# A change to a kernel

A Trainium2 kernel in Tile. Each change is traced through the code before it is run; then its result is given, and at the end why.

## The inputs

From the reference program:

~~~python
D_MODEL = 2048
BATCH = 1
SEQ = 256
DEPTH = 1
HG_HEADS = 8
HG_KDIM = 128
HG_VDIM = 128
HG_QF = HG_HEADS * HG_KDIM
HG_WIDTH = HG_HEADS * HG_VDIM
HG_CHUNK = 64
AT_HEADS = 16
AT_KV_HEADS = 2
AT_HEAD_DIM = 64
AT_GROUP = AT_HEADS // AT_KV_HEADS
AT_WIDTH = AT_HEADS * AT_HEAD_DIM
AT_KV_WIDTH = AT_KV_HEADS * AT_HEAD_DIM
WINDOW = 128
BLOCK = 128
D_FF = 4 * D_MODEL
EPS = 1e-6
SPLIT_SIZES = (HG_QF, HG_QF, HG_WIDTH, HG_WIDTH, AT_WIDTH, AT_KV_WIDTH, AT_KV_WIDTH, D_MODEL, D_MODEL)
D_IN = sum(SPLIT_SIZES)
kernel_name = "hybrid_hgrn2_swa_sink_gated"
_drawn_inputs = setup_inputs
def setup_inputs(seed: int = 0) -> dict:
    key = jax.random.key(seed)
    ks = jax.random.split(key, 14)
    f32 = jnp.float32
    L = DEPTH
    return {
        "x": jax.random.normal(ks[0], (BATCH, SEQ, D_MODEL), f32),
        "norm_mix": 1.0 + 0.1 * jax.random.normal(ks[1], (L, D_MODEL), f32),
        "w_in": jax.random.normal(ks[2], (L, D_MODEL, D_IN), f32) * D_MODEL ** -0.5,
        "lb_logits": 0.5 * jax.random.normal(ks[3], (L, HG_QF), f32),
        "hg_norm": 1.0 + 0.1 * jax.random.normal(ks[4], (L, HG_VDIM), f32),
        "q_norm": 1.0 + 0.1 * jax.random.normal(ks[5], (L, AT_HEAD_DIM), f32),
        "k_norm": 1.0 + 0.1 * jax.random.normal(ks[6], (L, AT_HEAD_DIM), f32),
        "sinks": 0.5 * jax.random.normal(ks[7], (L, AT_HEADS), f32),
        "w_hg_out": jax.random.normal(ks[8], (L, HG_WIDTH, D_MODEL), f32) * HG_WIDTH ** -0.5,
        "w_at_out": jax.random.normal(ks[9], (L, AT_WIDTH, D_MODEL), f32) * AT_WIDTH ** -0.5,
        "w_out": jax.random.normal(ks[10], (L, D_MODEL, D_MODEL), f32) * D_MODEL ** -0.5,
        "norm_ffn": 1.0 + 0.1 * jax.random.normal(ks[11], (L, D_MODEL), f32),
        "w_up": jax.random.normal(ks[12], (L, D_MODEL, D_FF), f32) * D_MODEL ** -0.5,
        "w_down": jax.random.normal(ks[13], (L, D_FF, D_MODEL), f32) * (0.5 * D_FF ** -0.5),
    }
def setup_inputs(seed=0):
    import zlib
    import numpy as np
    out = dict(_drawn_inputs(seed))
    spreads = {}
    factors = {'q_norm': 3.847, 'k_norm': 3.766, 'sinks': 36.931}
    for name, (base, spread) in spreads.items():
        noise = np.random.default_rng([zlib.crc32(name.encode()), seed]).standard_normal(out[name].shape)
        drawn = base * np.exp(spread * noise) if base else spread * noise
        out[name] = __import__('jax').numpy.asarray(drawn.astype(out[name].dtype))
    for name, factor in factors.items():
        out[name] = (out[name] * factor).astype(out[name].dtype)
    return out
~~~

## The kernel

This version passes the check below. Parts that the changes do not touch are left out, as marked.

~~~python
import math
from contextlib import ExitStack
import numpy as np
import concourse.bass as bass
import concourse.tile as tile
from concourse import mybir
from concourse._compat import with_exitstack
F32 = mybir.dt.float32
F32R = mybir.dt.float32r
I32 = mybir.dt.int32
AF = mybir.ActivationFunctionType
ALU = mybir.AluOpType
AX = mybir.AxisListType
PSUM = bass.MemoryType.PSUM
P = 128
T = 256
D = 2048
KT = D // P
EPS = 1e-6
HG_HEADS = 8
AT_HEADS = 16
CHUNK = 64
D_FF = 8192
LN2 = math.log(2.0)
N_IN = 74
N_UP = D_FF // P
N_DOWN = 2 * KT * 2
C_ID, C_DIST, C_MASK = 0, 128, 512
R_D, R_ONES, R_BLK = 0, 384, 512
C_W = 640
P_NM, P_NF, P_LB, P_HGN, P_QN, P_KN, P_SINK = 0, 16, 32, 40, 41, 42, 43
P_W = 59
@with_exitstack
def trunk_kernel(
    ctx: ExitStack,
    tc: tile.TileContext,
    x: bass.AP,
    par: bass.AP,
    cst: bass.AP,
    csr: bass.AP,
    w_in: bass.AP,
    w_mix: bass.AP,
# ... lines 43 to 46 left out
):
    nc = tc.nc
    ctx.enter_context(tc.manual_schedule())
    base = ctx.enter_context(tc.tile_pool(name="base", bufs=1))
    raws = ctx.enter_context(tc.tile_pool(name="raws", bufs=4))
    split = ctx.enter_context(tc.tile_pool(name="split", bufs=4))
    ev = ctx.enter_context(tc.tile_pool(name="ev", bufs=2))
    psm = ctx.enter_context(tc.tile_pool(name="psm", bufs=4, space=PSUM))
    pss = ctx.enter_context(tc.tile_pool(name="pss", bufs=4, space=PSUM))
# ... lines 56 to 64 left out
    S_MIX = N_IN
    S_OUT = S_MIX + KT
    S_FF = S_OUT + KT
    S_END = len(chunks)
    AHEAD = 3
    N_START = 4
    START_LEAD = 4
    params = base.tile([P, P_W], F32, name="params")
    consts = base.tile([P, C_W], F32, name="consts")
    cr = base.tile([P, C_W], F32R, name="cr")
    rstd = base.tile([P, T], F32, name="rstd")
    lb = base.tile([P, HG_HEADS], F32, name="lb")
    omlb = base.tile([P, HG_HEADS], F32, name="omlb")
    kn8 = base.tile([P, 1], F32, name="kn8")
    ident = consts[:, C_ID : C_ID + P]
    cum = cr[:, R_D : R_D + 384]
    ones = cr[:, R_ONES : R_ONES + P]
    blk64 = cr[:, R_BLK : R_BLK + P]
    dist = consts[:, C_DIST : C_DIST + 384]
    mask = consts[:, C_MASK : C_MASK + P].bitcast(I32)
    hgn = params[:, P_HGN : P_HGN + 1]
    qng = params[:, P_QN : P_QN + 1]
    kng = params[:, P_KN : P_KN + 1]
    raw_of, hi_of, lo_of = {}, {}, {}
    def load(i):
        if i < S_END:
            raw_of[i] = raws.tile([P, KT, P], F32, tag="raw", name=f"raw{i}")
            nc.sync.dma_start(raw_of[i], chunks[i])
    def split_hi(h):
        i, q = divmod(h, 2)
        if N_START <= i < S_END:
            hi = hi_of[h] = split.tile([P, 8, P], F32R, tag="hi", bufs=4, name=f"hi{h}")
            nc.scalar.copy(hi, raw_of[i][:, 8 * q : 8 * q + 8, :])
    def split_lo(h):
        i, q = divmod(h, 2)
        if N_START <= i < S_END:
            lo = lo_of[h] = split.tile([P, 8, P], F32R, tag="lo", bufs=3, name=f"lo{h}")
            nc.vector.tensor_sub(lo, raw_of[i][:, 8 * q : 8 * q + 8, :], hi_of[h].bitcast(F32))
    def split_act(dst, src, slot_hi=0, slot_lo=1, eng=None):
        if eng is None:
            nc.scalar.copy(dst[..., slot_hi, :], src)
        else:
            eng.tensor_copy(dst[..., slot_hi, :], src)
        nc.vector.tensor_sub(dst[..., slot_lo, :], src, dst[..., slot_hi, :].bitcast(F32))
    def mm_part(ps, act, k0, hi, lo, first, last):
        n = hi.shape[1]
        for k in range(n):
            nc.tensor.matmul(
                ps,
                lhsT=hi[:, k, :],
                rhs=act[:, k0 + k, :, :].rearrange("p a t -> p (a t)"),
                start=(first and k == 0),
                stop=False,
            )
            nc.tensor.matmul(
                ps[:, T : 2 * T],
                lhsT=lo[:, k, :],
                rhs=act[:, k0 + k, 0, :],
                start=False,
                stop=(last and k == n - 1),
            )
    def psum_main(i):
        return psm.tile([P, 2 * T], F32, tag="mm", name=f"mm{i}")
    def psum_side(n):
        return pss.tile([P, 512], F32, tag="sd", name=n)
    def total(ps, n):
        t = ev.tile([P, T], F32, tag="t", name=f"t{n}")
        s = ev.tile([P, T], F32, tag="s", bufs=3, name=f"s{n}")
        nc.scalar.copy(t, ps[:, T : 2 * T])
        nc.vector.tensor_add(s, ps[:, 0:T], t)
        return s
    def mean_eps(ps, n, v):
        nc.vector.tensor_scalar(v, ps, 1.0 / n, EPS, ALU.mult, ALU.add)
        return v
    def rsqrt_start(v, new, name):
        r, t = new(f"r_{name}"), new(f"t_{name}")
        nc.scalar.activation(r, v, AF.Ln)
        nc.scalar.activation(r, r, AF.Exp, scale=-0.5)
        nc.scalar.activation(t, r, AF.Square)
        return v, r, t
    def rsqrt_finish(v, r, t):
        nc.vector.scalar_tensor_tensor(t, t, -0.5, v, ALU.mult, ALU.mult)
        nc.vector.scalar_tensor_tensor(r, t, 1.5, r, ALU.add, ALU.mult)
        return r
    pools = {}
    def open_pool(name, bufs):
        st = ExitStack()
        pools[name] = (st, st.enter_context(tc.tile_pool(name=name, bufs=bufs)))
        return pools[name][1]
    def close_pool(name):
        pools.pop(name)[0].close()
    pe_side, post = {}, {}
    def at_pe(s, f):
        pe_side.setdefault(s, []).append(f)
    def at_post(s, f):
        post.setdefault(s, []).append(f)
    acts = {}
    def new_act(key, tag):
        acts[key] = base.tile([P, KT, 2, T], F32R, tag=tag, name=key)
        return acts[key]
    hT = new_act("hT", "A")
    xs = base.tile([P, KT, 2, T], F32, tag="C", name="xs")
    xv = xs[:, :, 0, :]
    sqv = xs[:, :, 1, :]
    nc.scalar.preload_act_table(AF.Sqrt)
    nc.sync.dma_start(params, par)
    ap_pool = open_pool("aq", 1)
    aqz = ap_pool.tile([P, 8, T], F32, name="aqz")
    akz = ap_pool.tile([P, T], F32, name="akz")
    avz = ap_pool.tile([P, T], F32, name="avz")
    avt = ap_pool.tile([P, 2, P], F32, name="avt")
    start = open_pool("start", 6)
    cr0 = start.tile([P, C_W], F32, bufs=1, name="cr0")
    raw0 = [start.tile([P, KT, P], F32, bufs=1, name=f"raw{i}") for i in range(N_START)]
    def load_x(lo, hi):
        nc.sync.dma_start(xv[:, lo:hi, :], x[:, lo:hi, :])
    def load_w(i, q):
        nc.sync.dma_start(raw0[i][:, 4 * q : 4 * q + 4, :], chunks[i][:, 4 * q : 4 * q + 4, :])
    load_x(0, 2)
    load_w(0, 0)
    load_x(2, 4)
    for i in range(1, N_START):
        load_w(i, 0)
    for q in range(1, 4):
        load_x(4 * q, 4 * q + 4)
        for i in range(N_START):
            load_w(i, q)
        if q == 1:
            nc.sync.dma_start(cr0, csr)
            nc.sync.dma_start(consts, cst)
    for i in range(N_START, N_START + AHEAD):
        load(i)
    def x_part(lo, hi):
        for k in range(lo, hi):
            g = params[:, P_NM + k : P_NM + k + 1]
            nc.scalar.activation(hT[:, k, 0, :], xv[:, k, :], AF.Copy, scale=g)
            nc.vector.scalar_tensor_tensor(
                hT[:, k, 1, :], xv[:, k, :], g, hT[:, k, 0, :].bitcast(F32), ALU.mult, ALU.subtract
            )
        nc.gpsimd.tensor_mul(sqv[:, lo:hi, :], xv[:, lo:hi, :], xv[:, lo:hi, :])
    units = [(i, q) for q in range(4) for i in range(N_START)]
    start_w = {}
    def start_split(n):
        if n >= len(units):
            return
        i, q = units[n]
        if i == 0 and q > 0:
            x_part(4 * q, 4 * q + 4)
            nc.gpsimd.tensor_add(sqv[:, 0:4, :], sqv[:, 0:4, :], sqv[:, 4 * q : 4 * q + 4, :])
        src = raw0[i][:, 4 * q : 4 * q + 4, :]
        hi = start.tile([P, 4, P], F32R, tag="shi", name=f"shi{n}")
        lo = start.tile([P, 4, P], F32R, tag="slo", name=f"slo{n}")
        nc.scalar.copy(hi, src)
        nc.vector.tensor_sub(lo, src, hi.bitcast(F32))
        start_w[n] = hi, lo
    x_part(0, 2)
    start_split(0)
    x_part(2, 4)
    for n in range(1, START_LEAD):
        start_split(n)
    def fold_squares():
        for n in (2, 1):
            nc.gpsimd.tensor_add(sqv[:, 0:n, :], sqv[:, 0:n, :], sqv[:, n : 2 * n, :])
    def setup_small():
        nc.vector.tensor_copy(cr, cr0)
        nc.vector.tensor_scalar(kn8, kng, 0.125, None, ALU.mult)
        logit = params[:, P_LB : P_LB + HG_HEADS]
        nc.vector.tensor_sub(lb, logit, logit)
        nc.scalar.activation(lb, lb, AF.Exp)
        nc.vector.reciprocal(omlb, lb)
        nc.vector.tensor_mul(lb, lb, omlb)
        nc.vector.tensor_sub(lb, lb, lb)
        nc.vector.tensor_scalar(omlb, lb, -1.0, 1.0, ALU.mult, ALU.add)
    def sums(ps, lhsT, hi, lo):
        nc.tensor.matmul(ps, lhsT=lhsT, rhs=hi, start=True, stop=False)
        nc.tensor.matmul(ps, lhsT=lhsT, rhs=lo, start=False, stop=True)
    def rstd_tile(src, name):
        box = {}
        def parts():
            box["p"] = ev.tile([P, 2, T], F32R, tag="q", bufs=1, name=f"q_{name}")
            split_act(box["p"], src())
        def pe():
            box["ps"] = psum_side(f"ms_{name}")
            sums(box["ps"][:, 0:T], ones, box["p"][:, 0, :], box["p"][:, 1, :])
        def fin():
            v = ev.tile([P, T], F32, tag="t", name=f"v_{name}")
            r = ev.tile([P, T], F32, tag="s", bufs=3, name=f"r_{name}")
            nc.vector.tensor_scalar(v, box["ps"][:, 0:T], 1.0 / D, EPS, ALU.mult, ALU.add)
            nc.scalar.activation(r, v, AF.Sqrt)
            nc.vector.reciprocal(rstd, r)
            nc.vector.tensor_mul(r, rstd, rstd)
            nc.vector.tensor_mul(r, r, v)
            nc.vector.tensor_scalar(r, r, -0.5, 1.5, ALU.mult, ALU.add)
            nc.vector.tensor_mul(rstd, rstd, r)
        return parts, pe, fin
    parts, pe, fin = rstd_tile(lambda: sqv[:, 0, :], "1")
    at_post(4, setup_small)
    at_post(6, fold_squares)
    at_post(7, parts)
    at_pe(7, pe)
    at_post(8, fin)
    evac = {}
    def evac_z(ps, n, dst):
        s = total(ps, n)
        nc.gpsimd.tensor_mul(dst, s, rstd)
    hg = {}
    def to_hgrn():
        close_pool("start")
        hg["pool"] = hp = open_pool("hg", 1)
        hg["aT"] = [hp.tile([P, 4, P], F32, name=f"aT{i}") for i in range(2)]
        for t in hg["aT"]:
            nc.gpsimd.memset(t, 0.0)
    def group(g):
        b = 8 * g
        H = (2 * g, 2 * g + 1)
        st = {}
        def g2(n):
            return hg["pool"].tile([P, 2, T], F32, tag="g2", bufs=9, name=f"{n}_{g}")
        def g2r(n):
            return hg["pool"].tile([P, 4, P], F32R, tag="g2", bufs=9, name=f"{n}_{g}")
        def zt():
            if "z" not in st:
                st["z"] = hg["pool"].tile([P, 6, T], F32, tag="z", bufs=2, name=f"z_{g}")
            return st["z"]
        def vt():
            if "vT" not in st:
                st["vT"] = hg["pool"].tile([P, 2, T], F32, tag="vT", name=f"vT_{g}")
            return st["vT"]
# ... lines 293 to 296 left out
        def post_sig():
            z = zt()
            sg = st["sg"] = hg["pool"].tile([P, 4, T], F32, tag="sg", name=f"sg_{g}")
            nc.scalar.activation(z[:, 0:2, :], z[:, 0:2, :], AF.Sigmoid)
            nc.scalar.activation(sg, z[:, 2:6, :], AF.Sigmoid)
        def post_fg():
            z = zt()
            for i, h in enumerate(H):
                nc.vector.tensor_scalar(
                    z[:, i, :], z[:, i, :], omlb[:, h : h + 1], lb[:, h : h + 1], ALU.mult, ALU.add
                )
            small = st["small"] = hg["pool"].tile([P, 2, T], I32, tag="g2", bufs=9, name=f"small_{g}")
            nc.vector.tensor_scalar(small, z[:, 0:2, :], 2.0**-60, None, ALU.is_lt)
        def post_ln():
            fg = zt()[:, 0:2, :]
            lf, lfb = g2("lf"), g2("lfb")
            nc.scalar.activation(lfb, fg, AF.Ln, scale=2.0**62)
            nc.scalar.activation(lf, fg, AF.Ln)
            nc.scalar.preload_act_table_set("natural_log_exp_and_others")
            st.update(lf=lf, lfb=lfb)
        def post_guard():
            z = zt()
            nc.gpsimd.tensor_scalar(st["lfb"], st["lfb"], -62.0 * LN2, None, ALU.add)
            kf = st["kf"] = g2("kf")
            nc.gpsimd.tensor_scalar(kf, z[:, 0:2, :], -1.0, 1.0, ALU.mult, ALU.add)
            nc.gpsimd.tensor_mul(z[:, 2:6, :], z[:, 2:6, :], st["sg"])
        def post_pick():
            nc.vector.copy_predicated(st["lf"], st["small"], st["lfb"])
        def pe7():
            ps = psum_side(f"lfT_{g}")
            for t in range(2):
                for i in range(2):
                    nc.tensor.transpose(
                        ps[:, (2 * t + i) * P : (2 * t + i + 1) * P], st["lf"][:, i, t * P : (t + 1) * P], ident
                    )
            st["ps7"] = ps
        def post7():
            hi, lo = g2r("lfh"), g2r("lfl")
            ps = st["ps7"].rearrange("p (a b) -> p a b", a=4)
            nc.scalar.copy(hi, ps)
            nc.vector.tensor_sub(lo, ps, hi.bitcast(F32))
            st.update(lfh=hi, lfl=lo)
        def pe8():
            st["ps8"] = {}
            for t in range(2):
                for i in range(2):
                    ps = psum_side(f"cum_{g}_{t}{i}")
                    for n, w in enumerate((st["lfh"], st["lfl"])):
                        nc.tensor.matmul(
                            ps[:, 0:384], lhsT=w[:, 2 * t + i, :], rhs=cum, start=(n == 0), stop=(n == 1)
                        )
                    st["ps8"][t, i] = ps
        def post8(t):
            e, en = st["e"], st["en"]
            for i in range(2):
                ps = st["ps8"][t, i]
                nc.scalar.activation(e[:, i, t, :], ps[:, 0:384], AF.Exp)
                nc.scalar.activation(en[:, i, t * P : (t + 1) * P], ps[:, 0:P], AF.Exp, scale=-1.0)
        def post8a():
            st["e"] = hg["pool"].tile([P, 2, 2, 384], F32, tag="e", name=f"e_{g}")
            st["en"] = g2("en")
            post8(0)
        def post8b():
            post8(1)
        def pe9():
            ps = psum_side(f"vtr_{g}")
            for t in range(2):
                for i in range(2):
                    nc.tensor.transpose(
                        ps[:, (2 * t + i) * P : (2 * t + i + 1) * P], st["vT"][:, i, t * P : (t + 1) * P], ident
                    )
            st["ps9"] = ps
        def post9():
            e, z, kf = st["e"], zt(), st["kf"]
            qq = hg["pool"].tile([P, 2, 2, 2, P], F32, tag="qq", name=f"qq_{g}")
            kk, ks = g2("kk"), g2("ks")
            vtok = g2("vtok")
            for i in range(2):
                qf = z[:, 2 + i, :].rearrange("p (t c) -> p t c", t=2).unsqueeze(2).broadcast_to([P, 2, 2, P])
                nc.vector.tensor_mul(qq[:, i], e[:, i, :, 0:256].rearrange("p t (a c) -> p t a c", a=2), qf)
            nc.gpsimd.tensor_mul(
                ks.rearrange("p i (t c) -> p i t c", t=2),
                e[:, :, :, 256:384],
                kf.rearrange("p i (t c) -> p i t c", t=2),
            )
            nc.vector.tensor_mul(kk, kf, st["en"])
            nc.scalar.copy(vtok.rearrange("p i t -> p (i t)"), st["ps9"])
            st.update(qq=qq, kk=kk, ks=ks, vtok=vtok.rearrange("p i (t c) -> p (i t) c", t=2))
        def pe10():
            psk = psum_side(f"kst_{g}")
            psa = psum_side(f"a_{g}")
            for t in range(2):
                for i in range(2):
                    n = 2 * t + i
                    nc.tensor.matmul(
                        psa[:, n * P : (n + 1) * P],
                        lhsT=st["kk"][:, i, t * P : (t + 1) * P],
                        rhs=st["qq"][:, i, t, 0, :],
                        start=True,
                        stop=True,
                    )
                    nc.tensor.transpose(psk[:, n * P : (n + 1) * P], st["ks"][:, i, t * P : (t + 1) * P], ident)
            st.update(psk=psk, psa=psa)
        def post10():
            aT = hg["aT"][g % 2]
            kst = g2("kst").rearrange("p i (t c) -> p (i t) c", t=2)
            nc.scalar.copy(kst, st["psk"].rearrange("p (n c) -> p n c", n=4))
            nc.vector.copy_predicated(
                aT, mask.unsqueeze(1).broadcast_to([P, 4, P]), st["psa"].rearrange("p (n c) -> p n c", n=4)
            )
            st.update(aT=aT, kst=kst)
        def pe11():
            even, odd = psum_side(f"kv0_{g}"), psum_side(f"kv1_{g}")
            kv = {}
            for c in (0, 2, 1):
                r = slice((c % 2) * CHUNK, (c % 2) * CHUNK + CHUNK)
                for i in range(2):
                    n = 2 * (c // 2) + i
                    kv[i, c] = odd[:, i * P : (i + 1) * P] if c == 1 else even[:, n * P : (n + 1) * P]
                    nc.tensor.matmul(
                        kv[i, c], lhsT=st["kst"][r, n, :], rhs=st["vtok"][r, n, :], start=True, stop=True
                    )
            st["kv"] = kv
        def post11():
            S = hg["pool"].tile([P, 2, 3, P], F32, tag="S", name=f"S_{g}")
            kv = st["kv"]
            for i in range(2):
                nc.scalar.copy(S[:, i, 0, :], kv[i, 0])
            for c in (1, 2):
                col = P + (c % 2) * CHUNK + CHUNK - 1
                for i in range(2):
                    nc.vector.scalar_tensor_tensor(
                        S[:, i, c, :],
                        S[:, i, c - 1, :],
                        st["e"][:, i, c // 2, col : col + 1],
                        kv[i, c],
                        ALU.mult,
                        ALU.add,
                    )
            st["S"] = S
        def pe12():
            ps = psum_side(f"o_{g}")
            for i in range(2):
                for t in range(2):
                    o = i * T + t * P
                    nc.tensor.matmul(
                        ps[:, o : o + P],
                        lhsT=st["vtok"][:, 2 * t + i, :],
                        rhs=st["aT"][:, 2 * t + i, :],
                        start=True,
                        stop=False,
                    )
                    for c in (2 * t, 2 * t + 1):
                        if c == 0:
                            continue
                        h0 = (c % 2) * CHUNK
                        nc.tensor.matmul(
                            ps[:, o + h0 : o + h0 + CHUNK],
                            lhsT=st["S"][:, i, c - 1, :],
                            rhs=st["qq"][:, i, t, 1, h0 : h0 + CHUNK],
                            start=False,
                            stop=(c % 2 == 1),
                        )
            st["pso"] = ps
        def post12():
            o = st["o"] = hg["pool"].tile([P, 2, T], F32, tag="o", name=f"o_{g}")
            sq = st["sq"] = g2("osq")
            hi = st["sqh"] = g2r("osqh")
            ps = st["pso"].rearrange("p (i t) -> p i t", i=2)
            nc.scalar.activation(hi.rearrange("p n c -> p (n c)"), st["pso"], AF.Square)
            nc.vector.tensor_copy(o, ps)
            nc.gpsimd.tensor_mul(sq, o, o)
            nc.gpsimd.tensor_mul(o, o, zt()[:, 4:6, :])
        def post12b():
            lo = st["sql"] = g2r("osql")
            flat = "p i t -> p (i t)"
            nc.vector.tensor_sub(
                lo.rearrange("p n c -> p (n c)"),
                st["sq"].rearrange(flat),
                st["sqh"].rearrange("p n c -> p (n c)").bitcast(F32),
            )
        def pe13():
            ps = psum_side(f"oms_{g}")
            sums(ps, ones, *(st[n].rearrange("p n c -> p (n c)") for n in ("sqh", "sql")))
            st["psn"] = ps
        def post13():
            st["v"] = mean_eps(st["psn"].rearrange("p (i t) -> p i t", i=2), P, g2("ov"))
        def post13b():
            st["r"] = rsqrt_start(st["v"], g2, f"o{g}")
        def post14():
            o = st["o"]
            r = rsqrt_finish(*st["r"])
            nc.vector.scalar_tensor_tensor(o, o, hgn, r, ALU.mult, ALU.mult)
        def post15():
            split_act(acts["oact"][:, 2 * g : 2 * g + 2], st["o"])
        for kind, off, f in (
            (at_post, 13, post_sig),
            (at_post, 14, post_fg),
            (at_post, 15, post_ln),
            (at_post, 16, post_guard),
            (at_post, 17, post_pick),
            (at_pe, 18, pe7),
            (at_post, 19, post7),
            (at_pe, 20, pe8),
            (at_post, 21, post8a),
            (at_post, 22, post8b),
            (at_pe, 22, pe9),
            (at_post, 23, post9),
            (at_pe, 25, pe10),
            (at_post, 26, post10),
            (at_pe, 27, pe11),
            (at_post, 28, post11),
            (at_pe, 30, pe12),
            (at_post, 31, post12),
            (at_post, 32, post12b),
            (at_pe, 33, pe13),
            (at_post, 34, post13),
            (at_post, 35, post13b),
            (at_post, 36, post14),
            (at_post, 37, post15),
        ):
            kind(16 * g + off, f)
    for g in range(4):
        group(g)
    gp = {}
    def to_gates():
        close_pool("hg")
        gp["gates"] = open_pool("gates", 1)
        gp["g"] = gp["gates"].tile([P, 32, T], F32, name="gates_t")
        gp["at"] = open_pool("at", 2)
        gp["kd"] = gp["at"].tile([P, 2, 2, T], F32R, bufs=1, name="kd")
    S_AK, S_AV, S_AQ, S_G = 32, 33, 34, 42
    T_GATES = 91
    evac[S_AK] = [(1, 0, lambda ps, n: evac_z(ps, n, akz))]
    evac[S_AV] = [(1, 0, lambda ps, n: evac_z(ps, n, avz))]
    for j in range(8):
        evac[S_AQ + j] = [(1, 0, lambda ps, n, j=j: evac_z(ps, n, aqz[:, j, :]))]
    def avpe():
        gp["avps"] = psum_side("avps")
        for t in range(2):
            nc.tensor.transpose(gp["avps"][:, t * P : (t + 1) * P], avz[:, t * P : (t + 1) * P], ident)
    def avpost():
        nc.scalar.copy(avt, gp["avps"][:, 0:T].rearrange("p (t d) -> p t d", t=2))
    at_pe(2 * S_AV + 4, avpe)
    at_post(2 * S_AV + 5, avpost)
    def qknorm(s, z, gain, n, name):
        st = {}
        def new(m, dt=F32):
            return hg["pool"].tile([P, 512], dt, tag="g2", bufs=9, name=m)[:, 0:n]
        def a():
            sq, hi = st["sq"], st["hi"] = new(f"nq_{name}"), new(f"nh_{name}", F32R)
            nc.scalar.activation(hi, z, AF.Square)
            nc.gpsimd.tensor_mul(sq, z, z)
        def a2():
            st["lo"] = new(f"nl_{name}", F32R)
            nc.vector.tensor_sub(st["lo"], st["sq"], st["hi"].bitcast(F32))
        def b():
            st["ps"] = psum_side(f"nps_{name}")
            sums(st["ps"][:, 0:n], blk64, st["hi"], st["lo"])
        def c():
            st["v"] = mean_eps(st["ps"][:, 0:n], 64, new(f"nv_{name}"))
        def c2():
            st["r"] = rsqrt_start(st["v"], new, f"n{name}")
        def d():
            r = rsqrt_finish(*st["r"])
            nc.vector.scalar_tensor_tensor(z, z, gain, r, ALU.mult, ALU.mult)
# ... lines 563 to 569 left out
    def stack_k():
        kd = gp["kd"]
        for n, own in enumerate(halves):
            for r in halves:
                nc.scalar.copy(kd[r, n, 0, :], akz[own, :])
        for n, own in enumerate(halves):
            for r in halves:
                nc.vector.tensor_sub(kd[r, n, 1, :], akz[own, :], kd[own, n, 0, :].bitcast(F32))
    qs = {}
    def stack_q(j):
        t = qs[j] = gp["at"].tile([P, 2, T], F32R, tag="qs", bufs=3, name=f"qs_{j}")
        for n, own in enumerate(halves):
            nc.scalar.copy(t[own, n, :], aqz[own, j, :])
        for n, own in enumerate(halves):
            nc.vector.tensor_sub(t[halves[1 - n], n, :], aqz[own, j, :], t[own, n, :].bitcast(F32))
# ... lines 585 to 588 left out
    def pair(j, s):
        st = {}
        heads = (j, j + 8)
        def pool():
            return gp["at"]
        def a():
# ... lines 595 to 607 left out
        def a2():
            sc = pool().tile([P, 2, 384], F32, tag="sc", name=f"sc_{j}")
            mx = pool().tile([P, 2, 2], F32, tag="mx", name=f"mx_{j}")
# ... lines 611 to 626 left out
        def b():
            sc, mx = st["sc"], st["mx"]
            sm = pool().tile([P, 2, 2], F32, tag="sm", name=f"sm_{j}")
            es = pool().tile([P, 2, 2], F32, tag="es", name=f"es_{j}")
            for n, h in enumerate(heads):
                for q, sl in enumerate((slice(0, P), slice(P, 384))):
                    nc.scalar.activation(
                        sc[:, n, sl], sc[:, n, sl], AF.Exp, bias=mx[:, n, q : q + 1], accum_out=sm[:, n, q : q + 1]
                    )
                nc.scalar.activation(es[:, n, :], mx[:, n, :], AF.Exp, bias=params[:, P_SINK + h : P_SINK + h + 1])
            st.update(sm=sm, es=es)
        def b2():
            sc, sm = st["sc"], st["sm"]
            nc.vector.tensor_add(sm, sm, st["es"])
            nc.vector.reciprocal(sm, sm)
            for n in range(2):
                nc.gpsimd.tensor_scalar(sc[:, n, 0:P], sc[:, n, 0:P], sm[:, n, 0:1], None, ALU.mult)
                nc.scalar.activation(sc[:, n, P:384], sc[:, n, P:384], AF.Copy, scale=sm[:, n, 1:2])
        def c():
            st["pt"] = []
            for n in range(2):
                ps = psum_side(f"pt_{j}_{n}")
                for m in range(3):
                    nc.tensor.transpose(
                        ps[:, m * P : (m + 1) * P], st["sc"][:, n, m * P : (m + 1) * P], ident
                    )
                st["pt"].append(ps)
        def c2():
            pT = pool().tile([P, 2, 384], F32, tag="pT", bufs=1, name=f"pT_{j}")
            nc.scalar.copy(pT[:, 0, :], st["pt"][0][:, 0:384])
            nc.vector.tensor_copy(pT[:, 1, :], st["pt"][1][:, 0:384])
            st["pT"] = pT
        def d():
            ps = psum_side(f"po_{j}")
            for n in range(2):
                r = slice(64 * n, 64 * n + 64)
                nc.tensor.matmul(ps[r, 0:T], lhsT=avt[:, 0, r], rhs=st["pT"][:, n, 0:T], start=True, stop=False)
            for n in range(2):
                r = slice(64 * n, 64 * n + 64)
                nc.tensor.matmul(ps[r, P:T], lhsT=avt[:, 1, r], rhs=st["pT"][:, n, T:384], start=False, stop=True)
            st["po"] = ps
        def d2():
            split_act(acts["oact"][:, 8 + j], st["po"][:, 0:T])
# ... lines 670 to 680 left out
    S_SIG = 73
    def evac_gate(ps, n):
        i = n - S_G
        dst = gp["g"][:, i, :]
        evac_z(ps, n, dst)
        if n >= S_SIG:
            nc.scalar.activation(dst, dst, AF.Sigmoid)
    for i in range(32):
        evac[S_G + i] = [(1, 0, evac_gate)]
    def sig_batch(lo, hi):
        v = gp["g"][:, lo:hi, :]
        nc.scalar.activation(v, v, AF.Sigmoid)
# ... lines 693 to 697 left out
    def evac_mix(j):
        y = {}
        def branch(b):
            def f(ps, n):
                y[b] = total(ps, f"{n}_{b}")
                nc.gpsimd.tensor_mul(y[b], y[b], gp["g"][:, 16 * b + j, :])
                if b:
                    nc.gpsimd.tensor_add(y[0], y[0], y[1])
            return f
        return [(0, 0, branch(0)), (1, 0, branch(1)), (1, 1, lambda ps, n: split_act(acts["mixT"][:, j], y[0]))]
    for j in range(KT):
        evac[S_MIX + j] = evac_mix(j)
    def open_ff():
        close_pool("gates")
        close_pool("aq")
        p = open_pool("ff", 1)
        gp["x2"] = p.tile([P, KT, T], F32, name="x2")
        acts["h2"] = p.tile([P, KT, 2, T], F32R, name="h2")
        gp["acc"] = p.tile([P, T], F32, name="acc")
        gp["sq"] = p.tile([P, T], F32, name="sqt")
        for q in range(4):
            nc.sync.dma_start(gp["x2"][:, 4 * q : 4 * q + 4, :], x[:, 4 * q : 4 * q + 4, :])
    def add_out(ps, j):
        xj = gp["x2"][:, j, :]
        nc.vector.tensor_add(xj, xj, ps[:, T : 2 * T])
        nc.vector.tensor_add(xj, xj, ps[:, 0:T])
# ... lines 724 to 741 left out
    parts, pe, fin = rstd_tile(lambda: gp["acc"], "2")
# ... lines 743 to 745 left out
    def evac_up(k):
        box = {}
        def f(ps, n):
            box["s"] = s = total(ps, n)
            nc.vector.scalar_tensor_tensor(s, s, 0.0, rstd, ALU.max, ALU.mult)
        def q(ps, n):
            nc.scalar.activation(box["s"], box["s"], AF.Square)
            split_act(acts[f"u{k // 16}"][:, k % 16], box["s"], eng=nc.gpsimd)
        return [(1, 0, f), (1, 1, q)]
    def evac_down(j, half):
        def f(ps, n):
            add_out(ps, j)
            if half == 1:
                nc.sync.dma_start(out[:, j, :], gp["x2"][:, j, :])
        return [(1, 0, f)]
    jobs = []
# ... lines 762 to 767 left out
    for half in range(2):
        for k in range(32):
            jobs.append(("one", lambda: acts["h2"], evac_up(k)))
        for j in range(KT):
            jobs.append(("d0", lambda: acts["u0"], None))
            jobs.append(("d1", lambda: acts["u1"], evac_down(j, half)))
    assert len(jobs) == S_END
    fresh = {8: [("oact", "C")], S_MIX + 1: [("mixT", "A")], S_FF + 1: [("u0", "A"), ("u1", "C")]}
    due = {}
    def finish(ef, half, tick, ps, i):
        for which, delay, f in ef or ():
            if which == half:
                due.setdefault(tick + delay, []).append(lambda f=f: f(ps, i))
    ps = None
    start_ps = []
    for tick in range(2 * S_END + 2):
        i, odd = divmod(tick, 2)
        if not odd:
            if i >= N_START:
                load(i + AHEAD)
            for key, tag in fresh.get(i, ()):
                new_act(key, tag)
        if tick == 2 * N_START:
            to_hgrn()
        if tick == T_GATES:
# ... lines 793 to 799 left out
        if i < N_START:
            for n in (2 * tick, 2 * tick + 1):
                j, q = units[n]
                if q == 0:
                    start_ps.append(psum_main(j) if j < 2 else psum_side(f"mm{j}"))
                mm_part(start_ps[j], hT, 4 * q, *start_w.pop(n), q == 0, q == 3)
                start_split(n + START_LEAD)
                if q == 3:
                    finish(jobs[j][2], 1, 2 * N_START + 1 + j, start_ps[j], j)
        elif i < S_END:
            kind, act, ef = jobs[i]
            if kind == "mix" or (kind != "d1" and not odd):
                ps = psum_main(tick)
            first = kind == "mix" or (kind != "d1" and not odd)
            last = kind == "mix" or (kind != "d0" and odd == 1)
            mm_part(ps, act(), 8 * odd, hi_of.pop(tick), lo_of.pop(tick), first, last)
            t0 = tick + 1 + 2 * (i == S_FF)
            if i >= S_G:
                t0 = max(t0, T_GATES + i - S_G)
            finish(ef, odd, t0, ps, i)
        for f in post.get(tick, []):
            f()
# ... lines 822 to 824 left out
_PROGRAM_INPUTS = ("xT", "par", "cst", "csr", "w_in_t", "w_mix_t", "w_out_t", "w_up_t", "w_down_t")
def _constants():
    c = np.zeros((P, C_W), np.float32)
    r = np.zeros((P, C_W), np.float32)
    i = np.arange(P)
    s, q = i[:, None], i[None, :]
    same = (s // CHUNK) == (q // CHUNK)
    cum = (same & (s <= q)).astype(np.float32)
    ref = (same & (s % CHUNK <= CHUNK // 2 - 1)).astype(np.float32)
    neg = np.float32(-3.0e38)
    own = np.where(s >= q, -(s - q), neg)
    prev = np.where(q > s, -(s + P - q), neg)
    c[:, C_ID : C_ID + P] = np.eye(P, dtype=np.float32)
    c[:, C_DIST : C_DIST + P] = own
    c[:, C_DIST + P : C_DIST + 2 * P] = prev
    c[:, C_DIST + 2 * P : C_DIST + 3 * P] = own
    c[:, C_MASK : C_MASK + P] = cum
    r[:, R_D : R_D + P] = cum - ref
    r[:, R_D + P : R_D + 2 * P] = cum
    r[:, R_D + 2 * P : R_D + 3 * P] = (same & (s > q)).astype(np.float32)
    r[:, R_ONES : R_ONES + P] = 1.0
    r[:, R_BLK : R_BLK + P] = same.astype(np.float32)
    return c, r
def _tiles(w):
    k, f = w.shape
    return np.ascontiguousarray(w.reshape(k // P, P, f // P, P).transpose(2, 1, 0, 3))
def _layout(inputs):
    g = {n: np.asarray(v) for n, v in inputs.items()}
    x = g["x"].reshape(T, D)
    xT = np.ascontiguousarray(x.reshape(T, KT, P).transpose(2, 1, 0))
    par = np.empty((P, P_W), np.float32)
    par[:, P_NM : P_NM + KT] = g["norm_mix"].reshape(KT, P).T
    par[:, P_NF : P_NF + KT] = g["norm_ffn"].reshape(KT, P).T
    par[:, P_LB : P_LB + HG_HEADS] = g["lb_logits"].reshape(HG_HEADS, P).T
    par[:, P_HGN] = g["hg_norm"].reshape(P)
    par[:, P_QN] = np.tile(g["q_norm"].reshape(64), 2)
    par[:, P_KN] = np.tile(g["k_norm"].reshape(64), 2)
    par[:, P_SINK : P_SINK + AT_HEADS] = g["sinks"].reshape(1, AT_HEADS)
    perm = np.concatenate(
        [np.concatenate([np.arange(64 * j, 64 * j + 64), np.arange(64 * (j + 8), 64 * (j + 8) + 64)]) for j in range(8)]
    )
    o_q, o_f, o_i, o_g, o_aq, o_ak, o_av, o_hg = 0, 1024, 2048, 3072, 4096, 5120, 5248, 5376
    order = []
    for gr in range(4):
        for o in (o_f, o_q, o_g, o_i):
            order.append(np.arange(o + 256 * gr, o + 256 * gr + 256))
    order.append(np.arange(o_ak, o_ak + 128))
    order.append(np.arange(o_av, o_av + 128))
    order.append(o_aq + perm)
    order.append(np.arange(o_hg, o_hg + 4096))
    order = np.concatenate(order)
    w_in_t = _tiles(g["w_in"].reshape(D, -1)[:, order])
    w_mix = np.concatenate([g["w_hg_out"].reshape(1024, D), g["w_at_out"].reshape(1024, D)[perm]], axis=0)
    w_down = g["w_down"].reshape(2, 2, KT, P, KT, P)
    w_down_t = np.ascontiguousarray(w_down.transpose(0, 4, 1, 3, 2, 5)).reshape(N_DOWN, P, KT, P)
    cst, csr = _constants()
    return {
        "xT": xT,
        "par": par,
        "cst": cst,
        "csr": csr,
# ... lines 886 to 891 left out
def kernel(**inputs):
# ... lines 893 to 896 left out
    args = [
        nc.dram_tensor(n, arrays[n].shape, mybir.dt.from_np(arrays[n].dtype), kind="ExternalInput").ap()
        for n in _PROGRAM_INPUTS
    ]
    out = nc.dram_tensor("outT", (P, KT, T), F32, kind="ExternalOutput").ap()
# ... lines 902 to 907 left out
~~~

## The check

Each version is built for the chip and then run in the instruction-level simulator with its race detector on. The run must end, and the outputs must be finite and agree with the reference within bounds. A version can fail by a data race, a semaphore race, a deadlock, NaN or inf, wrong values, a read of memory that it has not written, or a refusal by the build. The simulator fills memory that was never written with NaN and refuses most reads of bytes that still belong to an earlier tile. Tile gives a tile its slot at its first write; tiles of one tag take their slots in the order in which the code first writes them, while other ready work may be reordered; a deadlock over slots is found when the kernel is built.

## Change 1, to the kernel above

~~~diff
--- before.py
+++ after.py
@@ -26,8 +26,9 @@
 N_UP = D_FF // P
 N_DOWN = 2 * KT * 2
 C_ID, C_DIST, C_MASK = 0, 128, 512
-R_D, R_ONES, R_BLK = 0, 384, 512
+R_D, R_ONES, R_BLK = 0, 512, 640
 C_W = 640
+R_W = 768
 P_NM, P_NF, P_LB, P_HGN, P_QN, P_KN, P_SINK = 0, 16, 32, 40, 41, 42, 43
 P_W = 59
 @with_exitstack
@@ -68,16 +69,17 @@
     S_END = len(chunks)
     AHEAD = 3
     N_START = 4
+    T_START = 10
     START_LEAD = 4
     params = base.tile([P, P_W], F32, name="params")
     consts = base.tile([P, C_W], F32, name="consts")
-    cr = base.tile([P, C_W], F32R, name="cr")
+    cr = base.tile([P, R_W], F32R, name="cr")
     rstd = base.tile([P, T], F32, name="rstd")
     lb = base.tile([P, HG_HEADS], F32, name="lb")
     omlb = base.tile([P, HG_HEADS], F32, name="omlb")
     kn8 = base.tile([P, 1], F32, name="kn8")
     ident = consts[:, C_ID : C_ID + P]
-    cum = cr[:, R_D : R_D + 384]
+    cum = (cr[:, R_D : R_D + 384], cr[:, R_D + P : R_D + P + 384])
     ones = cr[:, R_ONES : R_ONES + P]
     blk64 = cr[:, R_BLK : R_BLK + P]
     dist = consts[:, C_DIST : C_DIST + 384]
@@ -167,33 +169,33 @@
     xv = xs[:, :, 0, :]
     sqv = xs[:, :, 1, :]
     nc.scalar.preload_act_table(AF.Sqrt)
-    nc.sync.dma_start(params, par)
+    nc.scalar.dma_start(params, par)
     ap_pool = open_pool("aq", 1)
     aqz = ap_pool.tile([P, 8, T], F32, name="aqz")
     akz = ap_pool.tile([P, T], F32, name="akz")
     avz = ap_pool.tile([P, T], F32, name="avz")
     avt = ap_pool.tile([P, 2, P], F32, name="avt")
     start = open_pool("start", 6)
-    cr0 = start.tile([P, C_W], F32, bufs=1, name="cr0")
+    cr0 = aqz[:, 0:3, :].rearrange("p j t -> p (j t)")
     raw0 = [start.tile([P, KT, P], F32, bufs=1, name=f"raw{i}") for i in range(N_START)]
     def load_x(lo, hi):
         nc.sync.dma_start(xv[:, lo:hi, :], x[:, lo:hi, :])
     def load_w(i, q):
         nc.sync.dma_start(raw0[i][:, 4 * q : 4 * q + 4, :], chunks[i][:, 4 * q : 4 * q + 4, :])
-    load_x(0, 2)
+    load_x(0, 1)
     load_w(0, 0)
-    load_x(2, 4)
+    load_x(1, 4)
     for i in range(1, N_START):
         load_w(i, 0)
     for q in range(1, 4):
         load_x(4 * q, 4 * q + 4)
         for i in range(N_START):
             load_w(i, q)
-        if q == 1:
-            nc.sync.dma_start(cr0, csr)
-            nc.sync.dma_start(consts, cst)
-    for i in range(N_START, N_START + AHEAD):
-        load(i)
+    load(N_START)
+    load(N_START + 1)
+    nc.sync.dma_start(cr0, csr)
+    nc.sync.dma_start(consts, cst)
+    load(N_START + 2)
     def x_part(lo, hi):
         for k in range(lo, hi):
             g = params[:, P_NM + k : P_NM + k + 1]
@@ -217,9 +219,9 @@
         nc.scalar.copy(hi, src)
         nc.vector.tensor_sub(lo, src, hi.bitcast(F32))
         start_w[n] = hi, lo
-    x_part(0, 2)
+    x_part(0, 1)
     start_split(0)
-    x_part(2, 4)
+    x_part(1, 4)
     for n in range(1, START_LEAD):
         start_split(n)
     def fold_squares():
@@ -260,9 +262,9 @@
     parts, pe, fin = rstd_tile(lambda: sqv[:, 0, :], "1")
     at_post(4, setup_small)
     at_post(6, fold_squares)
-    at_post(7, parts)
-    at_pe(7, pe)
-    at_post(8, fin)
+    at_post(8, parts)
+    at_pe(8, pe)
+    at_post(9, fin)
     evac = {}
     def evac_z(ps, n, dst):
         s = total(ps, n)
@@ -343,17 +345,18 @@
                     ps = psum_side(f"cum_{g}_{t}{i}")
                     for n, w in enumerate((st["lfh"], st["lfl"])):
                         nc.tensor.matmul(
-                            ps[:, 0:384], lhsT=w[:, 2 * t + i, :], rhs=cum, start=(n == 0), stop=(n == 1)
+                            ps[:, 0:384], lhsT=w[:, 2 * t + i, :], rhs=cum[t], start=(n == 0), stop=(n == 1)
                         )
                     st["ps8"][t, i] = ps
         def post8(t):
             e, en = st["e"], st["en"]
             for i in range(2):
                 ps = st["ps8"][t, i]
-                nc.scalar.activation(e[:, i, t, :], ps[:, 0:384], AF.Exp)
-                nc.scalar.activation(en[:, i, t * P : (t + 1) * P], ps[:, 0:P], AF.Exp, scale=-1.0)
+                nc.scalar.activation(e[:, i, t * 384 : (t + 1) * 384], ps[:, 0:384], AF.Exp)
+                r = slice(P * (1 - t), P * (2 - t))
+                nc.scalar.activation(en[:, i, t * P : (t + 1) * P], ps[:, r], AF.Exp, scale=-1.0)
         def post8a():
-            st["e"] = hg["pool"].tile([P, 2, 2, 384], F32, tag="e", name=f"e_{g}")
+            st["e"] = hg["pool"].tile([P, 2, 768], F32, tag="e", name=f"e_{g}")
             st["en"] = g2("en")
             post8(0)
         def post8b():
@@ -368,72 +371,57 @@
             st["ps9"] = ps
         def post9():
             e, z, kf = st["e"], zt(), st["kf"]
-            qq = hg["pool"].tile([P, 2, 2, 2, P], F32, tag="qq", name=f"qq_{g}")
-            kk, ks = g2("kk"), g2("ks")
+            by_tile = "p i (t c) -> p i t c"
+            own = e[:, :, P : P + 512].rearrange(by_tile, t=2)
+            q4 = z[:, 2:4, :].rearrange(by_tile, t=2)
+            k4 = kf.rearrange(by_tile, t=2)
+            qq, kk = g2("qq"), g2("kk")
+            cross, carry = g2("cross"), g2("carry")
+            x4 = cross.rearrange("p a (i t c) -> p a i t c", i=2, t=2)
+            y4 = carry.rearrange("p a (i c) -> p a i c", i=2)
+            nc.vector.tensor_mul(qq.rearrange(by_tile, t=2), own[:, :, :, 0:P], q4)
+            nc.gpsimd.tensor_mul(y4[:, 0], e[:, :, 0:P], kf[:, :, 0:P])
+            nc.vector.tensor_mul(kk, kf, st["en"])
+            nc.gpsimd.tensor_mul(x4[:, 1], own[:, :, :, 192:256], k4[:, :, :, 0:64])
+            nc.vector.tensor_mul(x4[:, 0], own[:, :, :, 128:192], q4[:, :, :, 64:P])
+            nc.gpsimd.tensor_mul(y4[:, 1], e[:, :, 640:768], z[:, 2:4, P:T])
             vtok = g2("vtok")
-            for i in range(2):
-                qf = z[:, 2 + i, :].rearrange("p (t c) -> p t c", t=2).unsqueeze(2).broadcast_to([P, 2, 2, P])
-                nc.vector.tensor_mul(qq[:, i], e[:, i, :, 0:256].rearrange("p t (a c) -> p t a c", a=2), qf)
-            nc.gpsimd.tensor_mul(
-                ks.rearrange("p i (t c) -> p i t c", t=2),
-                e[:, :, :, 256:384],
-                kf.rearrange("p i (t c) -> p i t c", t=2),
-            )
-            nc.vector.tensor_mul(kk, kf, st["en"])
             nc.scalar.copy(vtok.rearrange("p i t -> p (i t)"), st["ps9"])
-            st.update(qq=qq, kk=kk, ks=ks, vtok=vtok.rearrange("p i (t c) -> p (i t) c", t=2))
+            st.update(qq=qq, kk=kk, x4=x4, y4=y4, vtok=vtok.rearrange("p i (t c) -> p (i t) c", t=2))
         def pe10():
             psk = psum_side(f"kst_{g}")
             psa = psum_side(f"a_{g}")
+            x4, y4 = st["x4"], st["y4"]
             for t in range(2):
                 for i in range(2):
-                    n = 2 * t + i
+                    o = (2 * t + i) * P
+                    tok = slice(t * P, (t + 1) * P)
                     nc.tensor.matmul(
-                        psa[:, n * P : (n + 1) * P],
-                        lhsT=st["kk"][:, i, t * P : (t + 1) * P],
-                        rhs=st["qq"][:, i, t, 0, :],
-                        start=True,
-                        stop=True,
+                        psa[:, o : o + P], lhsT=st["kk"][:, i, tok], rhs=st["qq"][:, i, tok], start=True, stop=True
                     )
-                    nc.tensor.transpose(psk[:, n * P : (n + 1) * P], st["ks"][:, i, t * P : (t + 1) * P], ident)
+                    nc.tensor.matmul(
+                        psa[0:CHUNK, o + CHUNK : o + P], lhsT=x4[:, 1, i, t, :], rhs=x4[:, 0, i, t, :], start=True, stop=True
+                    )
+            for i in range(2):
+                nc.tensor.transpose(psk[:, i * P : (i + 1) * P], y4[:, 0, i, :], ident)
             st.update(psk=psk, psa=psa)
         def post10():
             aT = hg["aT"][g % 2]
-            kst = g2("kst").rearrange("p i (t c) -> p (i t) c", t=2)
-            nc.scalar.copy(kst, st["psk"].rearrange("p (n c) -> p n c", n=4))
+            kst = st["kst"] = hg["pool"].tile([P, 2, P], F32, tag="kst", name=f"kst_{g}")
+            nc.scalar.copy(kst, st["psk"][:, 0:T].rearrange("p (n c) -> p n c", n=2))
             nc.vector.copy_predicated(
                 aT, mask.unsqueeze(1).broadcast_to([P, 4, P]), st["psa"].rearrange("p (n c) -> p n c", n=4)
             )
-            st.update(aT=aT, kst=kst)
+            st["aT"] = aT
         def pe11():
-            even, odd = psum_side(f"kv0_{g}"), psum_side(f"kv1_{g}")
-            kv = {}
-            for c in (0, 2, 1):
-                r = slice((c % 2) * CHUNK, (c % 2) * CHUNK + CHUNK)
-                for i in range(2):
-                    n = 2 * (c // 2) + i
-                    kv[i, c] = odd[:, i * P : (i + 1) * P] if c == 1 else even[:, n * P : (n + 1) * P]
-                    nc.tensor.matmul(
-                        kv[i, c], lhsT=st["kst"][r, n, :], rhs=st["vtok"][r, n, :], start=True, stop=True
-                    )
-            st["kv"] = kv
+            ps = st["psS"] = psum_side(f"kv_{g}")
+            for i in range(2):
+                nc.tensor.matmul(
+                    ps[:, i * P : (i + 1) * P], lhsT=st["kst"][:, i, :], rhs=st["vtok"][:, i, :], start=True, stop=True
+                )
         def post11():
-            S = hg["pool"].tile([P, 2, 3, P], F32, tag="S", name=f"S_{g}")
-            kv = st["kv"]
-            for i in range(2):
-                nc.scalar.copy(S[:, i, 0, :], kv[i, 0])
-            for c in (1, 2):
-                col = P + (c % 2) * CHUNK + CHUNK - 1
-                for i in range(2):
-                    nc.vector.scalar_tensor_tensor(
-                        S[:, i, c, :],
-                        S[:, i, c - 1, :],
-                        st["e"][:, i, c // 2, col : col + 1],
-                        kv[i, c],
-                        ALU.mult,
-                        ALU.add,
-                    )
-            st["S"] = S
+            S = st["S"] = hg["pool"].tile([P, 2, P], F32, tag="S", name=f"S_{g}")
+            nc.scalar.copy(S, st["psS"][:, 0:T].rearrange("p (n c) -> p n c", n=2))
         def pe12():
             ps = psum_side(f"o_{g}")
             for i in range(2):
@@ -444,19 +432,9 @@
                         lhsT=st["vtok"][:, 2 * t + i, :],
                         rhs=st["aT"][:, 2 * t + i, :],
                         start=True,
-                        stop=False,
+                        stop=t == 0,
                     )
-                    for c in (2 * t, 2 * t + 1):
-                        if c == 0:
-                            continue
-                        h0 = (c % 2) * CHUNK
-                        nc.tensor.matmul(
-                            ps[:, o + h0 : o + h0 + CHUNK],
-                            lhsT=st["S"][:, i, c - 1, :],
-                            rhs=st["qq"][:, i, t, 1, h0 : h0 + CHUNK],
-                            start=False,
-                            stop=(c % 2 == 1),
-                        )
+                nc.tensor.matmul(ps[:, o : o + P], lhsT=st["S"][:, i, :], rhs=st["y4"][:, 1, i, :], start=False, stop=True)
             st["pso"] = ps
         def post12():
             o = st["o"] = hg["pool"].tile([P, 2, T], F32, tag="o", name=f"o_{g}")
@@ -515,7 +493,7 @@
             (at_post, 36, post14),
             (at_post, 37, post15),
         ):
-            kind(16 * g + off, f)
+            kind(16 * g + off + (g == 0), f)
     for g in range(4):
         group(g)
     gp = {}
@@ -805,7 +783,7 @@
                 mm_part(start_ps[j], hT, 4 * q, *start_w.pop(n), q == 0, q == 3)
                 start_split(n + START_LEAD)
                 if q == 3:
-                    finish(jobs[j][2], 1, 2 * N_START + 1 + j, start_ps[j], j)
+                    finish(jobs[j][2], 1, T_START + j // 2, start_ps[j], j)
         elif i < S_END:
             kind, act, ef = jobs[i]
             if kind == "mix" or (kind != "d1" and not odd):
@@ -814,6 +792,8 @@
             last = kind == "mix" or (kind != "d0" and odd == 1)
             mm_part(ps, act(), 8 * odd, hi_of.pop(tick), lo_of.pop(tick), first, last)
             t0 = tick + 1 + 2 * (i == S_FF)
+            if i < N_START + 4:
+                t0 = max(t0, T_START + i // 2)
             if i >= S_G:
                 t0 = max(t0, T_GATES + i - S_G)
             finish(ef, odd, t0, ps, i)
@@ -825,12 +805,11 @@
 _PROGRAM_INPUTS = ("xT", "par", "cst", "csr", "w_in_t", "w_mix_t", "w_out_t", "w_up_t", "w_down_t")
 def _constants():
     c = np.zeros((P, C_W), np.float32)
-    r = np.zeros((P, C_W), np.float32)
+    r = np.zeros((P, R_W), np.float32)
     i = np.arange(P)
     s, q = i[:, None], i[None, :]
     same = (s // CHUNK) == (q // CHUNK)
-    cum = (same & (s <= q)).astype(np.float32)
-    ref = (same & (s % CHUNK <= CHUNK // 2 - 1)).astype(np.float32)
+    ref = same & (s % CHUNK <= CHUNK // 2 - 1)
     neg = np.float32(-3.0e38)
     own = np.where(s >= q, -(s - q), neg)
     prev = np.where(q > s, -(s + P - q), neg)
@@ -838,12 +817,14 @@
     c[:, C_DIST : C_DIST + P] = own
     c[:, C_DIST + P : C_DIST + 2 * P] = prev
     c[:, C_DIST + 2 * P : C_DIST + 3 * P] = own
-    c[:, C_MASK : C_MASK + P] = cum
-    r[:, R_D : R_D + P] = cum - ref
-    r[:, R_D + P : R_D + 2 * P] = cum
-    r[:, R_D + 2 * P : R_D + 3 * P] = (same & (s > q)).astype(np.float32)
+    c[:, C_MASK : C_MASK + P] = s <= q
+    r[:, R_D : R_D + P] = s > q
+    r[:, R_D + P : R_D + 2 * P] = (same & (s <= q)).astype(np.float32) - ref
+    r[:, R_D + 256 : R_D + 320] = (same & (s <= q))[:, CHUNK:]
+    r[:, R_D + 320 : R_D + 384] = (same & (s > q))[:, :CHUNK]
+    r[:, R_D + 384 : R_D + 512] = s <= q
     r[:, R_ONES : R_ONES + P] = 1.0
-    r[:, R_BLK : R_BLK + P] = same.astype(np.float32)
+    r[:, R_BLK : R_BLK + P] = same
     return c, r
 def _tiles(w):
     k, f = w.shape
~~~

### Trace

1. The diff, in order.
 - Constants: `R_ONES` 512, `R_BLK` 640, new `R_W = 768`. `cr` widens to [128, 768], and `cum` becomes two 384-wide views.
 - Start: `params` loads on the scalar queue. `cr0` becomes a view of `aqz[:, 0:3, :]`. The csr and cst loads move behind raw4 and raw5. The first x part is 1 row block instead of 2.
 - `rstd`: parts, pe and fin move to ticks 8, 8, 9.
 - `pe8`/`post8`: `e` is [P, 2, 768], and `en` reads another column range.
 - `post9`: qq, kk, cross, carry and vtok all come from tag `g2`; `ks` and tag `qq` go.
 - `pe10` to `pe12`: a second matmul into `psa[0:64, ...]`, two transposes, one kv bank, new tag `kst`, smaller `S`, one state matmul per head.
 - Group 0 shifts by one tick, and `T_START = 10` gates the early evacuations.
 - `_constants` refills `r` and the mask.

2. Constants. `r` is (128, 768), and csr takes its DRAM shape from the array. The columns are 0:128 s>q, 128:256 D, 256:320 within-chunk cum for queries 64..127, 320:384 within-chunk suffix for keys 0..63, 384:512 s<=q, 512:640 ones, 640:768 blk. No column is left unfilled. `ref` is now bool, but the left side of the subtraction is float32, so numpy accepts it. `cum[0]` is 0:384 and `cum[1]` is 128:512; both stay below the ones.

3. Is `cr0` written before `setup_small` reads it? `aqz[:, 0:3, :]` flattens to 768 contiguous fp32, matching csr and `cr`. The DMA writes all of it, and the copy to `cr` depends on that DMA. Later writes to `aqz` start with job 34, long after, and Tile orders them behind the copy. Could the later DMA stall for ever? Ahead of it on sync are raw4 and raw5, which take two of four free `raws` slots, plus start loads into single-use tiles. None waits on the vector engine. The vector queue only waits longer.

4. The x parts. `load_x(0,1)` and `load_x(1,4)` cover 0..3, and `x_part(0,1)` and `x_part(1,4)` cover the same. The square adds read blocks 0:4 after both parts. The params DMA sits on scalar, a HWDGE issuer in the Trainium skill's page on DMA, and its readers get dependencies.

5. `rstd` timing. `fold_squares` runs at post 6. Unit 12, the last to add squares, is split at n=8, tick 4. Parts and pe share tick 8, as they shared tick 7 before. That demands posts before the side PE work in a tick; the old pair needed `box["p"]` in that order too. `fin` traces at 9, and the first evacuation is at 10, so `rstd` has its writer first. `sqv` is replaced by `oact` only at i=8, tick 16.

6. Evacuations and PSUM. Jobs 0,1 finish at 10 and jobs 2,3 at 11. For i=4 it is max(10, 12)=12; i=5 gives 12; i=6 gives 14; i=7 gives 16. Tag `mm` has 4 slots: mm0, mm1, mm8, mm10. mm12 needs one at tick 12, and mm0 went at tick 10. mm14 takes mm1's. Tag `sd` holds mm2, mm3 and ms_1 at tick 8, 3 of 4. Group 0's sigmoid is at 14, after job 5 at 12. Its `vT` parts come at 14 and 16, and pe9 is at 23.

7. Layout of `e`. t=0 fills 0:384 with suffix, D, X; t=1 fills 384:768 with D, X, prefix. `own = e[:, :, 128:640]` with t=2 gives 128:384 and 384:640, each D then X. `en` must take D: t=0 reads ps 128:256, t=1 reads 0:128. Both match `slice(P*(1-t), P*(2-t))`.

8. Does the algebra hold? Within a chunk, `qq`·`kk` is q·k·exp(cum difference), as before. For keys 0..63 and queries 64..127, x4[:,1] is k times decay to the chunk end, and x4[:,0] is q times decay from the next chunk's start; the product is exact. `psa` rows are keys, so `psa[0:CHUNK, o+CHUNK:o+P]` is the right block, and the mask s<=q now admits it. Keys above queries stay zero from the memset. Carry: k decayed to the end of tile 0, q decayed from the start of tile 1, with a state from zero. Only tile 1 needs it. The new exponents are sums of logs of gates, so they are not positive by construction.

9. Does the second start=True spoil the bank? The Trainium skill's PSUM page says such a matmul clears bits, not data, over the bank and its quadrants, and overwrites its own elements. Every psa group is one matmul, so nothing needs the cleared bits. In pe12, t=1 opens at o=i*T+128, and `o` keeps that value for the state matmul, which follows directly with start=False: bits set there, so it adds. Head 1's start comes after head 0 has closed.

10. Unwritten reads? `psk` is written in 0:256 and read in 0:T. `psS` is the same. kst [P,2,P] is full. The cross tile is [P,2,256]: i, t, 64 gives 256 per half, both halves written. Carry halves are likewise. `vtok[:, i]` is tile 0, from layout 2t+i. GpSimd operands are e, kf, z and g2 tiles, all SBUF.

11. Do nine `g2` slots suffice? In post9's program order: kf and en live, then qq, carry, kk make 5; en ends at kk, cross makes 5 again; kf ends there, vtok makes 5. qq, kk, cross end at pe10; carry and vtok last to pe12. Group 0 against group 1 at ticks 32 and 33: small, lfb, lf, kf, osqh, osq, osql make 7 at most. Against qknorm beside group 3 at 71..73: its stages hold at most 3 each, so 5+3=8 if one is active, while the old code held 3 of its own there. qknorm's schedule is left out. K data arrives at tick 66 and the first q pair near 72, so two full stages at 71..73 are unlikely, not excluded.

12. Other tags. `e_1` is first written at 37, and `e_0` is last read at 24. `kst` lives 26..27 and `S` 28..30 (one later in group 0). Each is free 16 ticks on. `sd` for group 0: cum takes four at 21, two leave at 22, two at 23, vtr at the end of 23. At 34 only oms_0 and lfT_1 are held.

13. Space, in bytes per partition. Base: 256+2560+3072+1024+96+65536 = 72544. raws 32768, split 28672, ev 7168: 141152. aq 11264: 152416. Start: 32768+24576 gives 209760 against about 208 KiB; the old layout was 2048 larger. The hg pool: 18432+12288+2048+4096+6144+2048+1024+1024+4096 = 51200, giving 203616, below the old one by 4608. The gates phase grows by 512; its printed tiles reach 204832, and left-out tiles must fit in about 8,000.

14. Weighing. No certain fault emerged. The riskiest new access is the overwrite of `psa[0:CHUNK, o + CHUNK : o + P]`; it is closed by `start=True, stop=True` on both matmuls of the pair and by the widened mask. What remains is `g2` pressure beside qknorm (a build-time deadlock) and unseen tiles in the gates phase. The forecast is a pass.

Verdict before the run: it passes the check (chance of passing: 88 in 100).

### Result

The version passed the check.

## Why change 1 passed

A near version read memory that it had not written, or went out of bounds:

~~~text
RuntimeError: Attempt to read data for sbuf tensor z_0_457 (id: 76) accessed memory that's potentially conflicting with
  - raw1_97 (line 180, id: 20)
~~~

From that version to this one:

~~~diff
--- before.py
+++ after.py
@@ -494,5 +494,5 @@
             (at_post, 37, post15),
         ):
-            kind(16 * g + off + (1 if g == 0 and off < 20 else 0), f)
+            kind(16 * g + off + (g == 0), f)
     for g in range(4):
         group(g)
@@ -784,5 +784,5 @@
                 start_split(n + START_LEAD)
                 if q == 3:
-                    finish(jobs[j][2], 1, T_START + j, start_ps[j], j)
+                    finish(jobs[j][2], 1, T_START + j // 2, start_ps[j], j)
         elif i < S_END:
             kind, act, ef = jobs[i]
@@ -794,5 +794,5 @@
             t0 = tick + 1 + 2 * (i == S_FF)
             if i < N_START + 4:
-                t0 = max(t0, T_START + i)
+                t0 = max(t0, T_START + i // 2)
             if i >= S_G:
                 t0 = max(t0, T_GATES + i - S_G)
~~~

The change moves the first evacuation from tick 9 to `T_START` and that of job 4 to tick 12, where job 5's stays (job 3's comes a tick earlier, at 11), and group 0's gate tile must be full before `post_sig` reads it. In `order`, jobs 0 and 1 give f, 2 and 3 give q, and 4 and 5 give g: together the six columns of `z_0`. `post_sig` applies Sigmoid to `z[:, 0:2, :]` and `z[:, 2:6, :]` at tick 13 + 1 = 14. With `t0 = max(t0, T_START + i // 2)`, jobs 4 and 5 both evacuate at max(10, 12) = 12 and max(12, 12) = 12, so all columns have writers first.

In the near version, `T_START + i` gave 14 for job 4 and 15 for job 5, while its `off < 20` term still put `post_sig` at 14. Column 5 was therefore read before its writer was traced, and Tile could not order that read behind a write not yet traced. Column 4 shared tick 14; its order rests on left-out lines. `z_0` lies in the pool opened after `start` closed, so the unwritten bytes still belonged to `raw1`, the tile the message names. The message names no instruction; the Sigmoid over `z[:, 2:6, :]` is the likely reader. Jobs 0 to 3 ended at 10 to 13 there, before 14. The ticks come from the code; the message confirms a read of bytes of `z_0` that still belonged to an earlier tile.

On a chip. No chip run of this version is shown, and a pass in the simulator leaves that open.

The trace in hindsight. The forecast was right. Step 6 decided it: "Group 0's sigmoid is at 14, after job 5 at 12", the comparison that the near version fails with job 5 at 15. Step 14 ranked the psa overwrite as riskiest instead of this one. The pass settles the g2 doubt of step 11 and the room for unseen gates tiles in step 13, as far as the build goes. Step 5's order of posts and side PE work within a tick rested on left-out lines, as did step 11's qknorm schedule.

To carry over. When evacuations are delayed in a hand-placed tick schedule, recompute the tick of every job that fills a shared tile and compare the latest one with the first post that reads the whole tile.
